# A change to a kernel

A Trainium2 kernel in Tile. Each change is traced through the code before it is run; then its result is given, and at the end why.

## The inputs

From the reference program:

~~~python
D_MODEL = 1024
BATCH = 1
SEQ = 1024
DEPTH = 1
DEC_BATCH = 8
DEC_SEQ = 16
PAST_LEN = 2048
CHUNK = 64
HEAD_DIM = 64
H_A = 8
H_B = 8
W_A = H_A * HEAD_DIM
W_B = H_B * HEAD_DIM
BAND_CHUNKS = 8
BAND_PAST = BAND_CHUNKS * CHUNK
BAND_LEN = BAND_PAST + CHUNK
MAX_REL = 128
Q_BLOCK = 128
PLE_DIM = 256
PEER_HEADS = 8
PEER_DK = 128
N_KEYS = 128
N_EXPERTS = N_KEYS * N_KEYS
PEER_TOPK = 16
PEER_TOKEN_BLOCK = 256
RMS_EPS = 1e-6
FORGET_BIAS_INIT = 3.0
IN_W = 3 * W_A + H_A + 3 * W_B + 2 * D_MODEL
IN_SPLITS = [int(s) for s in np.cumsum([W_A, W_A, W_A, H_A, W_B, W_B, W_B, D_MODEL])]
kernel_name = "fox_chunkband_peer_streaming_encoder"
~~~

The reference program's inputs, by name, type and shape:

~~~text
x_prompt: float32 [1, 1024, 1024]
x_sample: float32 [8, 16, 1024]
cache_a_k: float32 [1, 8, 2048, 8, 64]
cache_a_v: float32 [1, 8, 2048, 8, 64]
cache_a_logf: float32 [1, 8, 2048, 8]
cache_b_k: float32 [1, 8, 512, 8, 64]
cache_b_v: float32 [1, 8, 512, 8, 64]
p_prompt: float32 [1, 1, 1024, 256]
p_sample: float32 [1, 8, 16, 256]
g_mix: float32 [1, 1024]
w_in: float32 [1, 1024, 5128]
b_f: float32 [1, 8]
qn_a: float32 [1, 64]
kn_a: float32 [1, 64]
qn_b: float32 [1, 64]
kn_b: float32 [1, 64]
rel_bias_b: float32 [1, 8, 257]
w_up_a: float32 [1, 512, 1024]
w_up_b: float32 [1, 512, 1024]
w_out: float32 [1, 1024, 1024]
g_ffn: float32 [1, 1024]
peer_wq: float32 [1, 1024, 1024]
peer_subkeys: float32 [1, 8, 2, 128, 64]
peer_u: float32 [1, 16384, 1024]
peer_v: float32 [1, 16384, 1024]
g_ple: float32 [1, 1024]
w_ple_gate: float32 [1, 1024, 1024]
w_ple_proj: float32 [1, 256, 1024]
~~~

## The kernel

This version passes the check below. Parts that the changes do not touch are left out, as marked.

~~~python
# ... lines 1 to 5 stand in the diff
from concourse.masks import make_identity
F32 = mybir.dt.float32
F32R = mybir.dt.float32r
BF = mybir.dt.bfloat16
I32 = mybir.dt.int32
U32 = mybir.dt.uint32
AF = mybir.ActivationFunctionType
OP = mybir.AluOpType
AX = mybir.AxisListType
PSUM = bass.MemoryType.PSUM
P = 128
D = 1024
NT = 9
# ... lines 19 to 45 stand in the diff
        return stack.enter_context(tc.tile_pool(name=name, bufs=bufs, reuse_waits="tile", **kw))
    const = pool(top, "const")
    dram = pool(top, "dram", space=bass.MemoryType.DRAM)
    psb = psz = pss = None
    wide = [0]
    def psum(stack, nb, ns, w):
        nonlocal psb, psz, pss
        psb = pool(stack, f"psb{w}", nb, space=PSUM)
        psz = pool(stack, f"psz{w}", 2, space=PSUM)
        pss = pool(stack, f"pss{w}", ns, space=PSUM)
        wide[0] = w
    def sbank(name):
        return pss.tile([P, wide[0]], F32, tag="s2", name=name)
    small = pool(top, "small", SM)
    gat = steps = None
# ... lines 61 to 72 left out
    m_diag = const.tile([P, P], BF, name="m_diag")
    m_corner = const.tile([P, 64], BF, name="m_corner")
    nc.vector.memset(m_corner[0:64, :], 0.0)
    nc.vector.memset(m_corner[64:128, :], BIG)
    m_new = [const.tile([P, P], BF, name=f"m_new{s}") for s in range(2)]
    m_blk = [const.tile([P, P], BF, name=f"m_blk{s}") for s in range(2)]
    sel_p = const.tile([P, 8, P], F32R, name="sel_p")
# ... lines 80 to 83 left out
    def const_loads():
        nc.sync.dma_start(qn, I["qn"])
        nc.vector.tensor_scalar(qn, qn, -0.125, None, op0=OP.mult)
        nc.sync.dma_start(kn, I["kn"].rearrange("(o a) c -> o a c", o=1).broadcast_to([P, 2, P]))
        nc.sync.dma_start(bfv, I["b_f"].rearrange("(o a) -> o a", o=1).broadcast_to([P, 8]))
        nc.sync.dma_start(rb0, I["rb0"].rearrange("(o a) -> o a", o=1).broadcast_to([P, 8]))
# ... lines 90 to 92 left out
    fr = ExitStack()
    act = pool(fr, "act")
    wst = whl = lo_eng = None
    wmax = [512]
    def wpools(stack, name, w, ns, nh):
        nonlocal wst, whl
        wmax[0] = w
        wst = pool(stack, f"wst{name}", ns)
        whl = pool(stack, f"whl{name}", nh)
    carry = act.tile([40, 1], F32, name="carry")
    cP = act.tile([P, 1024], F32R, name="cP")
    ones = act.tile([P, 1], F32, name="ones")
    nc.vector.memset(ones, 1.0)
    def setup_masks(dec):
        sel_s = dec.tile([P, 8, P], F32R, name="sel_s", bufs=1)
        def tmp(name):
            return dec.tile([P, 512], F32, tag="kc", name=name, bufs=KC)
        zero = tmp("zero")[:, 0:P]
        nc.vector.memset(zero, 0.0)
        one = tmp("one")
        nc.vector.memset(one, 1.0)
        def keep(out, in_, pattern, fill, base, cm):
            nc.gpsimd.affine_select(out, in_, pattern=pattern, compare_op=OP.is_ge, fill=fill,
                                    base=base, channel_multiplier=cm)
        z = zero
        f = tmp("f")[:, 0:P]
        keep(f, z, [[-1, P]], BIG, 0, 1)
        nc.vector.tensor_copy(m_diag, f)
        z3 = z.rearrange("p (b j) -> p b j", j=16)
        for s in range(2):
            mk = tmp(f"mk{s}")
            a, b_, c, d_ = (mk[:, P * k:P * k + P] for k in range(4))
            a3, b3, c3, d3 = (x.rearrange("p (b j) -> p b j", j=16) for x in (a, b_, c, d_))
            keep(b3, z3, [[-32, 8], [0, 16]], BIG, 128 * s, 1)
            keep(b3, b3, [[32, 8], [0, 16]], BIG, 31 - 128 * s, -1)
            nc.vector.tensor_copy(m_blk[s], b_)
            keep(a3, b3, [[-32, 8], [-1, 16]], BIG, 128 * s, 1)
            keep(c3, z3, [[-32, 8], [-1, 16]], BIG, 128 * s - 16, 1)
            keep(d3, z3, [[32, 8], [0, 16]], BIG, 15 - 128 * s, -1)
            nc.vector.tensor_tensor(c, c, d_, op=OP.min)
            nc.vector.tensor_tensor(a, a, c, op=OP.max)
            nc.vector.tensor_copy(m_new[s], a)
        for q in range(2):
            t1 = tmp(f"t1{q}").rearrange("p (h c) -> p h c", h=4)
            t2 = tmp(f"t2{q}").rearrange("p (h c) -> p h c", h=4)
            o3 = one.rearrange("p (h c) -> p h c", h=4)
            for t, off in ((t1, 4 * q), (t2, 32 + 4 * q)):
                keep(t, o3, [[-1, 4], [0, P]], 0.0, -off, 1)
                keep(t, t, [[1, 4], [0, P]], 0.0, off, -1)
            nc.vector.tensor_tensor(sel_p[:, 4 * q:4 * q + 4, :], t1, t2, op=OP.add)
        for q in range(2):
            t1 = tmp(f"t1{q}s").rearrange("p (h c) -> p h c", h=4)
            t2 = tmp(f"t2{q}s").rearrange("p (h c) -> p h c", h=4)
            for t, off in ((t1, 0), (t2, 64)):
                for u in range(2):
                    for s in range(2):
                        v = t[:, 2 * u + s, :].rearrange("p (b h i) -> p b h i", b=4, h=2)
                        o4 = one[:, 0:P].rearrange("p (b h i) -> p b h i", b=4, h=2)
                        base = off + 32 * s + 2 * (2 * q + u)
                        keep(v, o4, [[-8, 4], [-1, 2], [0, 16]], 0.0, -base, 1)
                        keep(v, v, [[8, 4], [1, 2], [0, 16]], 0.0, base, -1)
            nc.vector.tensor_tensor(sel_s[:, 4 * q:4 * q + 4, :], t1, t2, op=OP.add)
        return sel_s
    def wload(src, nk, w, name, extra=None, eng=None):
        out = []
        tot = w + (8 if extra is not None else 0)
        for k0 in range(0, nk, 2):
            n = min(2, nk - k0)
            st = wst.tile([P, 2, wmax[0]], F32, tag="st", name=f"{name}s{k0}")
            nc.sync.dma_start(st[:, 0:n, 0:w], src[:, k0:k0 + n, :])
            if extra is not None:
                nc.sync.dma_start(st[:, 0:n, w:tot], extra[:, k0:k0 + n, :])
            hi = whl.tile([P, 2, wmax[0]], F32R, tag="hi", name=f"{name}h{k0}")
            lo = whl.tile([P, 2, wmax[0]], F32R, tag="lo", name=f"{name}l{k0}")
            nc.scalar.copy(hi[:, 0:n, 0:tot], st[:, 0:n, 0:tot])
            (eng or lo_eng).tensor_tensor(lo[:, 0:n, 0:tot], st[:, 0:n, 0:tot], hi[:, 0:n, 0:tot].bitcast(F32), op=OP.subtract)
            for j in range(n):
                out.append((hi[:, j, 0:tot], lo[:, j, 0:tot]))
        return out
    def mm3(out, lh, ll, ws, a=0, b=None, first=True, last=True):
        nk = len(ws)
        for k, (wh, wl) in enumerate(ws):
            nc.tensor.matmul(out, lh[:, k, :], wh[:, a:b], start=first and k == 0, stop=False)
            nc.tensor.matmul(out, lh[:, k, :], wl[:, a:b], start=False, stop=False)
            nc.tensor.matmul(out, ll[:, k, :], wh[:, a:b], start=False, stop=last and k == nk - 1)
    def rstd_of(ss, n, w, name):
        r = small.tile([P, 8], F32, tag="rstd", name=f"{name}r")
        nc.vector.tensor_scalar(r[:, 0:w], ss, 1.0 / n, EPS, op0=OP.mult, op1=OP.add)
        nc.gpsimd.tensor_tensor(r[:, 0:w], r[:, 0:w], half[:, 0:w], op=OP.pow)
        return r[:, 0:w]
    def transposed(aT, row, s0, name, scale=None):
        aTh, aTl = aT
        for q in range(2):
# ... lines 186 to 189 left out
            oh = aTh[:, 4 * q:4 * q + 4, s0:s0 + P]
            ol = aTl[:, 4 * q:4 * q + 4, s0:s0 + P]
            if scale is None:
# ... lines 193 to 197 left out
    def norm_phase(g, tiles, aT):
        rs = ExitStack()
        row = pool(rs, f"row{g}", 2, **({"side": "right"} if g == 0 else {}))
        xs = []
        for t in tiles:
            xs.append(row.tile([P, D], F32, tag="x", name=f"x{t}", bufs=len(tiles) if g == 0 else 2))
            nc.sync.dma_start(xs[-1], I["x"][t * P:(t + 1) * P, :])
            if len(xs) == 1:
                gm = row.tile([P, D], F32, name=f"gm{g}", bufs=1)
                nc.sync.dma_start(gm, I["gv"][0:1, :].broadcast_to([P, D]))
        if g == 0:
            const_loads()
        for n, t in enumerate(tiles):
            x = xs[n]
            sq = row.tile([P, D], F32, tag="sq", name=f"sq{t}")
            ss = small.tile([P, 8], F32, tag="ss", name=f"ss{t}")
            nc.scalar.activation(sq, x, AF.Square, accum_out=ss[:, 0:1])
            r = rstd_of(ss[:, 0:1], D, 1, f"n1{t}")
            nc.vector.scalar_tensor_tensor(sq, x, r, gm, op0=OP.mult, op1=OP.mult)
            transposed(aT, sq, n * P, f"n1{t}")
        rs.close()
    def attention_phase(g, tiles, aT, yT):
        st = ExitStack()
        nts = len(tiles)
        aTh, aTl = aT
        npr = max([t + 1 for t in tiles if t != TS] + [0])
        slot = {t: t for t in range(npr)}
        slot[TS] = npr
        WK = npr * P
        pmax[0] = WK
        wpools(st, f"u{g}", 392, 2, NH[g])
        at = pool(st, f"at{g}", 2)
        dec = pool(st, f"dec{g}", 2) if TS in tiles else None
        if dec is not None:
            with tc.high_priority(offset=SETUP):
                decode.sel = setup_masks(dec)
        fl = at.tile([P, nts, 8], F32, name=f"fl{g}", bufs=1)
        pending = []
# ... lines 236 to 242 stand in the diff
            if hi > 0:
                lo = 0 if br == 0 else max(0, hi - 4)
                if lo < hi:
                    nc.sync.dma_start(kT[:, lo * P:hi * P], kT_d[u, :, lo * P:hi * P])
                    nc.sync.dma_start(vU[:, lo:hi, :], v_d[u, :, lo:hi, :])
            Dn = None
            if br == 1:
                Dn = at.tile([P, 2, 256], F32, tag="Dn", name=f"Dn{g}{u}")
                nc.sync.dma_start(Dn, I["biasP"][u - 4])
                for h in range(2):
# ... lines 253 to 255 left out
                    nc.vector.memset(Dn[0:64, h, 192:256], BIG)
            return ws, kT, vU, Dn
        def project(u, n, t, ws, kT, vU, Dn):
            br = u // 4
            nm = f"{g}{u}{t}"
            z = zbank(f"z{nm}")
            w = 392 if u == UNITS[0] else 384
# ... lines 263 to 269 stand in the diff
            r = rstd_of(ss[:, 0:4], 64, 4, f"kq{nm}")
            nc.vector.tensor_tensor(kq.rearrange("p (h c) -> p h c", h=4), z[:, 0:256].rearrange("p (h c) -> p h c", h=4),
                                    r.unsqueeze(2).broadcast_to([P, 4, 64]), op=OP.mult)
            nc.vector.tensor_tensor(kq[:, 0:P], kq[:, 0:P], kn[:, br, :], op=OP.mult)
            vt = vU[:, slot[t], :]
            nc.scalar.copy(vt, z[:, 256:384])
            if br == 0:
                rows = slice(t * P, (t + 1) * P)
                ko, vo, cu = O["kA"], O["vA"], u
            elif t >= 4:
                rows = slice((t - 4) * P, (t - 3) * P)
                ko, vo, cu = O["kB"], O["vB"], u - 4
            else:
                ko = None
            if ko is not None:
                nc.sync.dma_start(ko[rows, cu * P:(cu + 1) * P], kq[:, 0:P])
                nc.sync.dma_start(vo[rows, cu * P:(cu + 1) * P], vt)
# ... lines 287 to 293 stand in the diff
                nc.scalar.copy(kTs, tp[:, 0:P])
                q4 = qp.rearrange("p a c -> p (a c)").rearrange("p (b h i) -> p b h i", b=8, h=2)
                for h in range(2):
                    s = slice(64 * h, 64 * h + 64)
                    nc.scalar.activation(q4[s, :, h, :], tp[s, P:2 * P].rearrange("p (b i) -> p b i", i=16),
                                         AF.Copy, scale=qn[s, br:br + 1])
                pending.append(decode(u, br, qp, kTs, vU[:, slot[TS], :], n, at, dec, yT))
            else:
                nc.scalar.copy(kT[:, t * P:(t + 1) * P], tp[:, 0:P])
                for h in range(2):
                    s = slice(64 * h, 64 * h + 64)
                    nc.scalar.activation(qp[s, h, :], tp[s, P:2 * P], AF.Copy, scale=qn[s, br:br + 1])
                if g < len(GROUPS) - 1:
                    nc.sync.dma_start(kT_d[u, :, t * P:(t + 1) * P], kT[:, t * P:(t + 1) * P])
                    nc.sync.dma_start(v_d[u, :, t, :], vt)
                pending.append([lambda: prompt(g, u, br, t, n, qp, kT, vU, Dn, at, yT)])
        def order(p):
            if TS not in tiles:
# ... lines 312 to 319 stand in the diff
            pending.clear()
            for n, t in enumerate(tiles):
                project(u, n, t, *unit)
                if u != UNITS[0]:
                    for f in last[n]:
                        f()
            last = order(list(pending))
            if u == UNITS[0]:
                logf(g, tiles, fl, at, dec)
        for l in last:
            for f in l:
                f()
        return st
    def logf(g, tiles, fl, at, dec):
        n = len(tiles)
        a = fl.rearrange("p n h -> p (n h)")
        w = n * 8
        l = [at.tile([P, 40], F32, name=f"lg{g}{i}", bufs=1) for i in range(6)]
# ... lines 338 to 340 left out
        nc.vector.tensor_scalar(w_, u_, 1.0, None, op0=OP.add)
        nc.vector.tensor_scalar(d_, w_, -1.0, None, op0=OP.add)
        nc.scalar.activation(w_, w_, AF.Ln)
        nc.vector.tensor_scalar(e_, d_, 0.0, None, op0=OP.is_equal)
        nc.vector.tensor_tensor(d_, d_, e_, op=OP.add)
# ... lines 346 to 349 left out
        nc.vector.tensor_tensor(t_, t_, e_, op=OP.add)
        nc.vector.tensor_scalar(w_, a, 0.0, None, op0=OP.min)
        l40 = at.tile([P, n, 40], F32, name=f"l40{g}", bufs=1)
# ... lines 353 to 357 left out
        lT = at.tile([P, pmax[0] // P, P], F32, tag="pT", name=f"lT{g}", bufs=PB[pmax[0] > 512]) if pmax[0] // P >= n else None
        lT = at.tile([P, n, P], F32, name=f"lT{g}", bufs=1) if lT is None else lT
        lT = lT[0:40, 0:n, :]
        for i, t in enumerate(tiles):
# ... lines 362 to 364 left out
        for i, t in enumerate(tiles):
            nc.sync.dma_start(O["lf"][:, t * P:(t + 1) * P], lT[0:8, i, :])
        pt = [t for t in tiles if t != TS]
        if pt:
            i0 = tiles.index(pt[0])
            c0, c1 = pt[0] * P, (pt[-1] + 1) * P
            if c0 == 0:
                nc.vector.memset(cP.bitcast(F32), 0.0)
            c32 = at.tile([P, pmax[0]], F32, tag="p", name=f"c32{g}", bufs=PB[pmax[0] > 512])[0:40, 0:c1 - c0]
# ... lines 374 to 380 stand in the diff
        if TS in tiles:
            i = tiles.index(TS)
            nc.sync.dma_start(lf_d, lT[0:8, i, :])
            cs = dec.tile([P, 2176], F32, tag="N", name="cs")
            for q in range(2):
                nc.sync.dma_start(cs[64 * q:64 * q + 64, 0:2048], I["lfA"])
                nc.sync.dma_start(cs[64 * q:64 * q + 64, 2048:2064], lf_d.rearrange("h (b i) -> b h i", i=16))
            nc.vector.tensor_tensor_scan(cs[:, 0:2064], ones.broadcast_to([P, 2064]), cs[:, 0:2064], 0.0, op0=OP.mult, op1=OP.add)
            cS = dec.tile([P, 2064], F32R, name="cS", bufs=1)
# ... lines 390 to 393 left out
    def softmax_rows(N, n, nmin, at, name):
        p = at.tile([P, pmax[0]], F32, tag="p", name=f"p{name}", bufs=PB[pmax[0] > 512])
# ... lines 396 to 400 left out
    def prompt(g, u, br, t, n, qp, kT, vU, Dn, at, yT):
        nm = f"{g}{u}{t}"
        nk = t + 1 if br == 0 else min(t, 4) + 1
        k0 = t + 1 - nk
        W = nk * P
        po = bank(f"po{nm}")
        both = W <= 512 and wide[0] == 1024
        for h in range(2):
# ... lines 409 to 411 left out
            for c0 in range(0, W, 512):
                c1 = min(W, c0 + 512)
                last = c1 == W
                rhs = kT[:, k0 * P + c0:k0 * P + c1]
                if br == 0:
                    nc.tensor.matmul(N[:, c0:c1], qp[:, h, :], rhs, start=True, stop=False)
                    nc.tensor.matmul(N[:, c0:c1], sel_p[:, 2 * u + h, :], cP[:, c0:c1], start=False, stop=not last)
                    if last:
                        nc.tensor.matmul(N[:, W - P:W], ident_b, m_diag, start=False, stop=True)
                else:
                    corner = nk == 5 and c0 == 0
                    nc.tensor.matmul(N[:, c0:c1], qp[:, h, :], rhs, start=True, stop=not corner)
# ... lines 424 to 426 left out
            if br == 0:
                nc.vector.tensor_reduce(mn[:, 0:1], N[:, 0:W], axis=AX.X, op=OP.min)
                m = mn[:, 0:1]
            else:
# ... lines 431 to 433 left out
                nc.vector.tensor_tensor_reduce(N[:, W - v:W], N[:, W - v:W], Dn[:, h, 256 - v:256], 1.0,
                                               mn[:, 0:1] if W > v else 3.0e38, OP.add, OP.min, mn[:, 1:2])
                m = mn[:, 1:2]
            p = softmax_rows(N[:, 0:W], W, m, at, f"{nm}{h}")
            pT = at.tile([P, pmax[0] // P, P], F32, tag="pT", name=f"pT{nm}{h}", bufs=PB[pmax[0] > 512])
# ... lines 439 to 447 left out
        nc.scalar.copy(yT[:, u, n * P:(n + 1) * P], po[:, 0:P])
    def decode(u, br, qp, kTs, vU, n, at, dec, yT):
        uu = u % 4
        L = 2048 if br == 0 else 512
        nj = L // P
        nk = nj + 1
        W = L + P
        q3 = qp.rearrange("p a c -> p (a c)").rearrange("p (b q) -> p b q", b=8)
        state = {}
        def scores(s):
# ... lines 458 to 479 left out
            for q in range(nch + 1):
                w = 512 if q < nch else P
                ps = sbank(f"S{nm}{q}")[:, 0:w]
                if br == 0:
# ... lines 484 to 487 left out
                    nc.tensor.matmul(ps, decode.sel[:, 2 * uu + s, :], rc, start=True, stop=False)
                if q == nch:
                    nc.tensor.matmul(ps, ident_b, (m_new if br == 0 else m_blk)[s], start=br == 1, stop=False)
                for b4 in range(4):
                    rhs = kc[b4][q] if q < nch else kTs
                    nc.tensor.matmul(ps[32 * b4:32 * b4 + 32, :], q3[:, 4 * s + b4, :], rhs,
                                     start=br == 1 and q < nch, stop=True)
                if br == 0:
# ... lines 496 to 505 left out
            if br == 0:
                nc.vector.tensor_reduce(mn[:, 6:7], mn[:, 0:nch + 1], axis=AX.X, op=OP.min)
            sm = small.tile([P, 2], F32, tag="smd", name=f"sm{nm}", bufs=3)
            nc.scalar.activation(N[:, 0:W], N[:, 0:W], AF.Exp, bias=mn[:, 6:7] if br == 0 else mn[:, 0:1],
# ... lines 510 to 512 left out
        def outputs(s):
            nm = f"d{u}{s}"
            N, sm = state[s]
            pT = dec.tile([P, 17, P], F32, tag="pT", name=f"pT{nm}", bufs=1)
# ... lines 517 to 523 left out
            for j0 in range(0, nk, 4):
                vcs = []
                for b4 in range(4):
# ... lines 527 to 529 left out
                    vc = dec.tile([P, 4, P], F32, tag="kc", name=f"vc{nm}{b4}{j0}", bufs=KC)
                    nc.sync.dma_start(vc, I["vA" if br == 0 else "vB"][4 * s + b4, uu, :, j0:j0 + 4, :])
# ... lines 532 to 537 left out
            ob = dec.tile([P, P], F32, tag="ob", name=f"ob{nm}")
# ... lines 539 to 541 left out
            for h in range(2):
                src = yd[64 * h:64 * h + 64, 0:P].rearrange("p (b h i) -> p b h i", b=4, h=2)[:, :, h, :]
                dst = yT[64 * h:64 * h + 64, u, n * P + 64 * s:n * P + 64 * s + 64].rearrange("p (b i) -> p b i", i=16)
                nc.scalar.copy(dst, src)
        return [lambda: scores(0), lambda: scores(1), lambda: outputs(0), lambda: outputs(1)]
    h1_d = [dram.tile([P, D], F32, name=f"h1_d{t}") for t in range(NT)]
    n2_d = [dram.tile([P, D], F32, name=f"n2_d{t}") for t in range(NT)]
    rt_d = [dram.tile([3, P, P], F32, name=f"rt_d{t}") for t in range(NT)]
    DT = list(DENSE)
    TD = len(DT) * P
    NC = TD // 64
    G_d = dram.tile([NC, P, P, 64], F32, name="G_d")
    h2_d = [dram.tile([P, D], F32, name=f"h2_d{t}") for t in range(NT)]
    ge_d = dram.tile([len(PRE), P, TD], F32, name="ge_d")
    def merge_phase(g, tiles, ym, aT, yT):
        st = ExitStack()
# ... lines 558 to 564 stand in the diff
        for cg in range(2):
# ... lines 566 to 572 stand in the diff
                    zp = zbank(f"zg{g}{cg}{br}{t}")
                    mm3(zp, aTh[:, :, ns], aTl[:, :, ns], ws)
                    tg = mg.tile([P, 512], F32, tag="tg", name=f"tg{g}{cg}{br}{t}", bufs=3)
                    nc.scalar.activation(tg, zp, AF.Tanh, scale=0.5)
                    pu = bank(f"pu{g}{cg}{br}{t}")
                    for k in range(4):
                        nc.tensor.matmul(pu, yT[:, 4 * br + k, ns], up[:, k, :], start=k == 0, stop=k == 3)
                    if br == 0:
                        nc.vector.scalar_tensor_tensor(mrow[n][:, cs], tg, 1.0, pu, op0=OP.add, op1=OP.mult)
                    else:
                        nc.vector.scalar_tensor_tensor(tg, tg, 1.0, pu, op0=OP.add, op1=OP.mult)
                        nc.vector.tensor_tensor(mrow[n][:, cs], mrow[n][:, cs], tg, op=OP.add)
        for n, t in enumerate(tiles):
            transposed(aT, mrow[n], n * P, f"mt{g}{t}", scale=0.5)
        m1.close()
        ym.close()
        wpools(st, f"o{g}", 512, 2, 6)
        mg = pool(st, f"mh{g}", 2)
        gf = mg.tile([P, D], F32, name=f"gf{g}", bufs=1)
        nc.sync.dma_start(gf, I["gv"][1:2, :].broadcast_to([P, D]))
        for cg in range(2):
            cs = slice(cg * 512, cg * 512 + 512)
            ws = wload(I["wout"][cg], 8, 512, f"wo{g}{cg}")
            for n, t in enumerate(tiles):
                ns = slice(n * P, n * P + P)
                xr = mg.tile([P, 512], F32, tag="xr", name=f"xr{g}{cg}{t}", bufs=3)
                nc.sync.dma_start(xr, I["x"][t * P:(t + 1) * P, cs])
                zp = zbank(f"zo{g}{cg}{t}")
                mm3(zp, aTh[:, :, ns], aTl[:, :, ns], ws)
                nc.vector.tensor_tensor(mrow[n][:, cs], zp, xr, op=OP.add)
        for n, t in enumerate(tiles):
            nc.sync.dma_start(h1_d[t], mrow[n])
            n2 = mg.tile([P, D], F32, tag="n2", name=f"n2{g}{t}", bufs=4)
            ss = small.tile([P, 8], F32, tag="ss", name=f"ss2{t}")
            nc.scalar.activation(n2, mrow[n], AF.Square, accum_out=ss[:, 0:1])
            r = rstd_of(ss[:, 0:1], D, 1, f"n2{t}")
            nc.vector.scalar_tensor_tensor(n2, mrow[n], r, gf, op0=OP.mult, op1=OP.mult)
            nc.sync.dma_start(n2_d[t], n2)
            transposed(aT, n2, n * P, f"n2t{g}{t}")
        st.close()
    def route_phase(g, tiles, aT, first=None):
        r2s = ExitStack()
        aTh, aTl = aT
        r2 = pool(r2s, f"r2{g}", 1, side="right")
        st = ExitStack()
        wpools(st, f"q{g}", 512, 2, 3)
        rt = pool(st, f"rt{g}", 2)
        if first is not None:
            first()
        iota16 = r2.tile([P, 1, 16], BF, name=f"iota16{g}")
        nc.gpsimd.iota(iota16, pattern=[[0, 1], [1, 16]], base=0, channel_multiplier=0,
# ... lines 624 to 626 left out
        for p in range(2):
            nc.sync.dma_start(skbd[64 * p:64 * p + 64, :, P * p:P * p + P], I["sk"][p])
        nts = len(tiles)
        T = nts * P
        nsp = -(-T // 512)
        Nw = T // nsp
        tops = [r2.tile([P, 16, 16], F32, name=f"tops{g}{n}") for n in range(nts)]
        topi = [r2.tile([P, 16, 16], mybir.dt.uint16, name=f"topi{g}{n}") for n in range(nts)]
        for h in range(8):
            sg = wst.tile([P, 8, P], F32, tag="st", name=f"wq{g}{h}s")
            nc.sync.dma_start(sg, I["wq"][h])
            hi = whl.tile([P, 8, P], F32R, tag="hi", name=f"wq{g}{h}h")
            lo = whl.tile([P, 8, P], F32R, tag="lo", name=f"wq{g}{h}l")
            nc.scalar.copy(hi, sg)
            lo_eng.tensor_tensor(lo, sg, hi.bitcast(F32), op=OP.subtract)
            qT = rt.tile([P, T], F32, tag="qT", name=f"qT{g}{h}")
            for s in range(nsp):
                c = slice(s * Nw, (s + 1) * Nw)
                ps = zbank(f"qp{g}{h}{s}")
# ... lines 646 to 650 left out
            for n, t in enumerate(tiles):
# ... lines 652 to 655 left out
                with tc.high_priority(offset=MID[g]):
# ... lines 657 to 659 left out
        st.close()
        res = {}
        with tc.high_priority(offset=MID[g]):
            for n, t in enumerate(tiles):
                res[t] = route_tile(r2, iota16, tops[n], topi[n], f"{g}{t}", t)
        return r2s, res
# ... lines 666 to 671 left out
    def route_tile(rt, iota16, tops, topi, nm, t):
        s4 = tops.rearrange("p (h q) k -> p h q k", q=2)
        cs = rt.tile([P, 8, 80], F32, tag="cs", name=f"cs{nm}")
        s1, s2 = s4[:, :, 0, :], s4[:, :, 1, :]
        nc.vector.tensor_tensor(cs[:, :, 0:64].rearrange("p h (a b) -> p h a b", b=8),
                                s1[:, :, 0:8].unsqueeze(3).broadcast_to([P, 8, 8, 8]),
                                s2[:, :, 0:8].unsqueeze(2).broadcast_to([P, 8, 8, 8]), op=OP.add)
        nc.vector.tensor_tensor(cs[:, :, 64:72], s1[:, :, 0:1].broadcast_to([P, 8, 8]), s2[:, :, 8:16], op=OP.add)
        nc.vector.tensor_tensor(cs[:, :, 72:80], s1[:, :, 8:16], s2[:, :, 0:1].broadcast_to([P, 8, 8]), op=OP.add)
# ... lines 681 to 685 left out
        sm = small.tile([P, 8], F32, tag="gs", name=f"gs{nm}", bufs=2)
        nc.vector.tensor_tensor(gt, bv, bv[:, :, 0:1].broadcast_to([P, 8, 16]), op=OP.subtract)
        nc.scalar.activation(gt, gt, AF.Exp)
        nc.vector.tensor_reduce(sm, gt, axis=AX.X, op=OP.add)
# ... lines 690 to 703 left out
        nc.vector.scalar_tensor_tensor(tt, c, -1.0, e9, op0=OP.add, op1=OP.mult)
        nc.vector.tensor_tensor(r, r, tt, op=OP.add)
# ... lines 706 to 708 left out
        nc.vector.tensor_tensor(ab[:, 1, :], tt, e8, op=OP.add)
# ... lines 710 to 713 left out
        for q in range(2):
            for hf in range(2):
                hs = slice(64 * hf, 64 * hf + 64)
                oh = rt.tile([P, 64, 16], BF, tag="oh", name=f"oh{nm}{q}{hf}", bufs=2)
                nc.scalar.copy(oh, ab[:, q, hs].unsqueeze(2).broadcast_to([P, 64, 16]))
                nc.vector.tensor_tensor(oh, oh, iota16.broadcast_to([P, 64, 16]), op=OP.is_equal)
                o4 = oh.rearrange("p (h k) a -> p h k a", h=4)
                nc.vector.tensor_tensor(o4, o4, i4[:, 4 * hf:4 * hf + 4, q, :].unsqueeze(2).broadcast_to([P, 4, 16, 16]),
                                        op=OP.mult)
                for w in (8, 4, 2):
                    nc.vector.tensor_tensor(oh[:, :, 0:w], oh[:, :, 0:w], oh[:, :, w:2 * w], op=OP.add)
                nc.vector.tensor_tensor(ij[:, q, hs], oh[:, :, 0], oh[:, :, 1], op=OP.add)
        if t in DENSE:
# ... lines 727 to 734 stand in the diff
    def gather_steps(tiles, res):
        for t in tiles:
            gi, gg = res[t]
            n2 = gat.tile([P, D], F32, tag="gn2", name=f"gn2{t}", bufs=1)
            nc.sync.dma_start(n2, n2_d[t])
            ya = gat.tile([P, D], F32, tag="gya", name=f"gya{t}", bufs=1)
            nc.sync.dma_start(ya, h1_d[t])
            hid = gat.tile([P, P], F32, tag="hid", name=f"hid{t}", bufs=1)
            for k in range(2 * P):
                r = gat.tile([P, D], F32, tag="ring", name=f"{'uv'[k // P]}{t}_{k % P}", bufs=RING)
                kk = k % P
                nc.gpsimd.indirect_dma_start(out=r, out_offset=None, in_=I["pu" if k < P else "pv"],
                                             in_offset=bass.IndirectOffsetOnAxis(ap=gi[:, kk:kk + 1], axis=0))
                if k < P:
                    nc.vector.scalar_tensor_tensor(r, r, 1.0, n2, op0=OP.mult, op1=OP.mult, accum_out=hid[:, kk:kk + 1])
                else:
                    nc.vector.scalar_tensor_tensor(ya, r, hid[:, kk:kk + 1], ya, op0=OP.mult, op1=OP.add)
                if k == P - 1:
                    nc.scalar.activation(hid, hid, AF.Gelu_apprx_tanh)
                    nc.vector.tensor_tensor(hid, hid, gg, op=OP.mult)
                if k == 2 * P - 1:
                    nc.sync.dma_start(h2_d[t], ya)
                yield
    def gathers(n, after=None):
        with ExitStack() as e:
            e.enter_context(tc.high_priority(offset=LOW))
            if after is not None:
                e.enter_context(tc.issue_after(after.ins))
            for _ in range(n):
                next(steps, None)
    def ple_phase(hp, gtiles, dtiles, yacc, aTd):
        st = ExitStack()
        ga = pool(st, "pga", side="right")
        pl = pool(st, "pl", 2)
        wpools(st, "p", 512, 2, 5)
        TG = len(gtiles) * P
        aTg = (ga.tile([P, 8, TG], F32R, name="aTgh"), ga.tile([P, 8, TG], F32R, name="aTgl"))
        gp = pl.tile([P, D], F32, name="gp", bufs=1)
        nc.sync.dma_start(gp, I["gv"][2:3, :].broadcast_to([P, D]))
        wpp = pl.tile([P, 2, 2, 512], F32, name="wpp", bufs=1)
        nc.sync.dma_start(wpp, I["wpp"].rearrange("c p k n -> p c k n"))
        items = []
        for n, t in enumerate(gtiles):
            items.append((t, n, aTg, None))
        for n, t in enumerate(dtiles):
            items.append((t, n, aTd, yacc[n]))
        for t, n, aT, h2 in items:
            if h2 is None:
                h2 = hp.tile([P, D], F32, tag="s", name=f"h2{t}", bufs=3)
                nc.sync.dma_start(h2, h2_d[t])
            n3 = hp.tile([P, D], F32, tag="s", name=f"n3{t}", bufs=3)
            ss = small.tile([P, 8], F32, tag="ss", name=f"ss3{t}")
            nc.scalar.activation(n3, h2, AF.Square, accum_out=ss[:, 0:1])
            r = rstd_of(ss[:, 0:1], D, 1, f"n3{t}")
            nc.vector.scalar_tensor_tensor(n3, h2, r, gp, op0=OP.mult, op1=OP.mult)
            transposed(aT, n3, n * P, f"n3t{t}")
        for cg in range(2):
            cs = slice(cg * 512, cg * 512 + 512)
            ws = wload(I["wpg"][cg], 8, 512, f"wp{cg}")
            for t, n, aT, h2 in items:
                ns = slice(n * P, n * P + P)
                pT = pl.tile([P, 2, P], F32, tag="pT", name=f"ppT{cg}{t}")
                nc.sync.dma_start(pT, I["pT"][:, :, t * P:(t + 1) * P])
                if h2 is None:
                    hr = pl.tile([P, 512], F32, tag="hr", name=f"hr{cg}{t}")
# ... lines 800 to 802 left out
                zp = zbank(f"zp{cg}{t}")
                mm3(zp, aT[0][:, :, ns], aT[1][:, :, ns], ws)
                tg = pl.tile([P, 512], F32, tag="tg", name=f"tgp{cg}{t}")
                nc.scalar.activation(tg, zp, AF.Tanh, scale=0.5)
                pp = bank(f"pp{cg}{t}")
                for k in range(2):
                    nc.tensor.matmul(pp, pT[:, k, :], wpp[:, cg, k, :], start=k == 0, stop=k == 1)
# ... lines 810 to 813 left out
    def expand_phase():
        st = ExitStack()
        ex = pool(st, "ex", 2)
        W = 8
        iota = ex.tile([P, W, P], BF, name="iota", bufs=1)
        nc.gpsimd.iota(iota, pattern=[[0, W], [1, P]], base=0, channel_multiplier=0, allow_small_or_imprecise_dtypes=True)
        iota_i = ex.tile([P, P, W], BF, name="iota_i", bufs=1)
        nc.gpsimd.iota(iota_i, pattern=[[1, P], [0, W]], base=0, channel_multiplier=0, allow_small_or_imprecise_dtypes=True)
# ... lines 822 to 832 left out
        ready = prepare(DT[0])
        for n, t in enumerate(DT):
            rb, gT = ready
            for c0 in range(0, P, W):
# ... lines 837 to 856 left out
                if c0 == 64 and n + 1 < len(DT):
                    ready = prepare(DT[n + 1])
                if c0 % 64 == 64 - W:
                    nc.sync.dma_start(G_d[2 * n + c0 // 64], stage)
        st.close()
    nsp = -(-TD // 512)
    Nw = TD // nsp
    def split(out_h, out_l, src, eng):
        nc.scalar.copy(out_h, src)
        return eng.tensor_tensor(out_l, src, out_h.bitcast(F32), op=OP.subtract)
    def hidden(dn, ge, j, n2h, n2l, eng, pre=False):
        us = dn.tile([P, D], F32, tag="s", name=f"us{j}", bufs=3).rearrange("p (k i) -> p k i", k=8)
        nc.sync.dma_start(us, I["uT"][j])
        uh = dn.tile([P, 8, P], F32R, tag="uh", name=f"uh{j}")
        ul = dn.tile([P, 8, P], F32R, tag="ul", name=f"ul{j}")
        split(uh, ul, us, eng)
# ... lines 873 to 877 left out
        for k in range(8):
            for q, (a, b) in enumerate(((uh, n2h), (uh, n2l), (ul, n2h))):
# ... lines 880 to 882 left out
        for sp in range(nsp):
            nc.scalar.activation(ge[:, sp * Nw:(sp + 1) * Nw], ps[sp][:, 0:Nw], AF.Gelu_apprx_tanh)
    def hidden_phase(dn, n2h, n2l):
        with tc.high_priority(offset=FILL):
            for q, j in enumerate(PRE):
                ge = dn.tile([P, TD], F32, tag="ge", name=f"gp{j}")
                hidden(dn, ge, j, n2h, n2l, nc.gpsimd, True)
                nc.sync.dma_start(ge_d[q], ge)
    def dense_phase(hp, yacc, n2h, n2l):
        st = ExitStack()
        dn = pool(st, "dn", 2)
        GR = 4
        def weights(j):
# ... lines 896 to 899 left out
            ge = hp.tile([P, TD], F32, tag="ge", name=f"ge{j}")
            if j in PRE:
                nc.sync.dma_start(ge, ge_d[PRE.index(j)])
            else:
                hidden(hp, ge, j, n2h, n2l, nc.vector)
            ge3 = ge.rearrange("p (c t) -> p c t", t=64)
# ... lines 906 to 912 stand in the diff
            nc.sync.dma_start(vs, I["pv"][j * P:(j + 1) * P, :])
            vh = dn.tile([P, D], F32R, tag="vh", name=f"vh{j}", bufs=4)
            vl = dn.tile([P, D], F32R, tag="vl", name=f"vl{j}", bufs=4)
            split(vh, vl, vs, nc.vector)
            return vh, vl
        def down(grp, jn):
            for n in range(len(DT)):
                ns = slice(n * P, n * P + P)
                py = sbank(f"py{jn}{n}")
                for q, (vh, vl, wh, wl) in enumerate(grp):
                    a, z = q == 0, q == len(grp) - 1
                    for hf in range(2):
                        c = slice(512 * hf, 512 * hf + 512)
                        nc.tensor.matmul(py[:, c], wh[:, ns], vh[:, c], start=a, stop=False)
                        nc.tensor.matmul(py[:, c], wh[:, ns], vl[:, c], start=False, stop=False)
                        nc.tensor.matmul(py[:, c], wl[:, ns], vh[:, c], start=False, stop=z)
                nc.vector.tensor_tensor(yacc[n], yacc[n], py, op=OP.add)
        ws = [weights(0)]
        for j in range(0, P, GR):
# ... lines 932 to 936 left out
            if j == 0:
                for n, t in enumerate(DT):
                    nc.sync.dma_start(yacc[n], h1_d[t])
            down([v + w for v, w in zip(vs, ws)], j)
            ws = ws[GR:]
        st.close()
    def drain(g, tiles, aT):
        ym = ExitStack()
# ... lines 945 to 1002 stand in the diff
    "b_f": (8,), "rb0": (8,), "biasP": (4, 128, 2, 256), "biasS": (8, 16, 528), "lfA": (64, 2048),
    "kA": (8, 4, 128, 2048), "vA": (8, 4, 128, 16, 128), "kB": (8, 4, 128, 512), "vB": (8, 4, 128, 4, 128),
    "wg": (2, 128, 8, 1024), "wup": (2, 128, 8, 512), "wout": (2, 128, 8, 512), "wq": (8, 128, 8, 128),
    "sk": (2, 64, 8, 128), "wpg": (2, 128, 8, 512), "wpp": (2, 128, 2, 512), "pT": (128, 2, 1152),
    "pu": (16384, 1024), "pv": (16384, 1024), "uT": (128, 128, 8, 128),
}
OUTS = {"y": (1152, 1024), "kA": (1152, 512), "vA": (1152, 512), "lf": (8, 1152), "kB": (640, 512), "vB": (640, 512)}
def layout(i):
    import numpy as np
# ... lines 1012 to 1015 left out
    for br in range(2):
        o = 0 if br == 0 else 1544
# ... lines 1018 to 1038 left out
    out = {
        "x": x, "gv": np.stack([a["g_mix"][0], a["g_ffn"][0], a["g_ple"][0]]),
        "wu": np.stack(units), "wfl": w[:, 1536:1544].reshape(8, 128, 8).transpose(1, 0, 2),
# ... lines 1042 to 1059 left out
def kernel(**inputs):
    import numpy as np
    import concourse.bacc as bacc
    from concourse.bass_utils import run_bass_kernel_spmd
# ... lines 1064 to 1071 left out
    with tile.TileContext(nc, schedule_with_timeline_sim=True) as tc:
        build(tc, ins, outs)
# ... lines 1074 to 1085 left out
~~~

## The check

Each version is built for the chip and then run in the instruction-level simulator with its race detector on. The run must end, and the outputs must be finite and agree with the reference within bounds. A version can fail by a data race, a semaphore race, a deadlock, NaN or inf, wrong values, a read of memory that it has not written, or a refusal by the build. The simulator fills memory that was never written with NaN and refuses most reads of bytes that still belong to an earlier tile. Tile gives a tile its slot at its first write; tiles of one tag take their slots in the order in which the code first writes them, while other ready work may be reordered; a deadlock over slots is found when the kernel is built.

## Change 1, to the kernel above

~~~diff
--- before.py
+++ after.py
@@ -1,5 +1,5 @@
-import math
 from contextlib import ExitStack
+from itertools import chain
 import concourse.bass as bass
 import concourse.tile as tile
 from concourse import mybir
@@ -19,27 +19,26 @@
 TS = 8
 BIG = 1.0e30
 EPS = 1e-6
-GROUPS = ([8, 0, 1, 2], [3, 4, 5, 6, 7])
-DENSE = (3, 4, 5, 6, 7)
+GROUPS = ([0, 1], [8, 2, 3], [4, 5, 6, 7])
+DENSE = (4, 5, 6, 7)
 PRE = tuple(range(3, 128, 4)) + tuple(range(1, 128, 32))
-KC = 15
+KC = 10
 NP = 4
 SM = 6
 PB = (2, 2)
 SETUP = -1500
 SC = 3
-NH = (6, 5)
+NH = (6, 5, 5)
 RING = 4
 GD = 2
 SR = 2
 UNITS = (4, 0, 1, 5, 2, 6, 3, 7)
 LOW = -1000000
-G0 = 400
-G1 = 5
-G2 = 5
+GA = 512
+GB = 300
 FILL = -300000
-MID = (-500000, 0)
-def build(tc, I, O, dbg=None, stop=None):
+MID = (-500000, -500000, 0)
+def build(tc, I, O):
     nc = tc.nc
     top = ExitStack()
     def pool(stack, name, bufs=1, **kw):
@@ -236,7 +235,7 @@
         def load_unit(u):
             br = u // 4
             ws = wload(I["wu"][u], 8, 384, f"wu{g}{u}", extra=I["wfl"] if u == UNITS[0] else None,
-                       eng=nc.vector if (u == UNITS[0]) == (g == 0) else None) if g == 0 else wload(I["wu"][u], 8, 384, f"wu{g}{u}", extra=I["wfl"] if u == UNITS[0] else None, eng=nc.gpsimd if u in UNITS[0:NP] else None)
+                       eng=(nc.vector if u == UNITS[0] else nc.gpsimd) if g == 0 else nc.gpsimd if u in UNITS[0:NP] else nc.vector)
             kT = at.tile([P, WK], F32, tag="kT", name=f"kT{g}{u}")
             vU = at.tile([P, npr + (TS in tiles), P], F32, tag="vU", name=f"vU{g}{u}")
             hi = min(x for x in tiles if x != TS)
@@ -263,7 +262,7 @@
             mm3(z[:, 0:w], aTh[:, :, n * P:(n + 1) * P], aTl[:, :, n * P:(n + 1) * P], ws)
             if u == UNITS[0]:
                 nc.vector.tensor_tensor(fl[:, n, :], z[:, 384:392], bfv, op=OP.add)
-            kq = at.tile([P, 256], F32, tag="kq", name=f"kq{nm}", bufs=3 if g == 0 else 2)
+            kq = at.tile([P, 256], F32, tag="kq", name=f"kq{nm}", bufs=3 if TS in tiles else 2)
             ss = small.tile([P, 8], F32, tag="ss", name=f"ssz{nm}")
             for h in range(4):
                 nc.scalar.activation(kq[:, 64 * h:64 * h + 64], z[:, 64 * h:64 * h + 64], AF.Square, accum_out=ss[:, h:h + 1])
@@ -287,7 +286,7 @@
             tp = bank(f"tp{nm}")
             nc.tensor.transpose(tp[:, 0:P], kq[:, 0:P], ident)
             nc.tensor.transpose(tp[:, P:2 * P], kq[:, P:2 * P], ident)
-            qp = at.tile([P, 2, P], F32, tag="qp", name=f"qp{nm}", bufs=2 * nts if g == 0 else nts + 1)
+            qp = at.tile([P, 2, P], F32, tag="qp", name=f"qp{nm}", bufs=2 * nts if TS in tiles else nts + 1)
             nc.gpsimd.memset(qp, 0.0)
             if t == TS:
                 kTs = at.tile([P, P], F32, tag="kTs", name=f"kTs{nm}")
@@ -312,8 +311,7 @@
                 return p
             d = p[tiles.index(TS)]
             r = [x for i, x in enumerate(p) if i != tiles.index(TS)]
-            out = [[d[0]], [r[0][0], d[1]], [r[1][0], d[2]], [r[2][0], d[3]]]
-            return out
+            return [[d[0]], [r[0][0], d[1]], [r[1][0], d[2], d[3]]]
         last = []
         for u in UNITS:
             unit = load_unit(u)
@@ -374,7 +372,7 @@
             nc.vector.tensor_tensor_scan(c32, ones[0:40, :].broadcast_to([40, c1 - c0]),
                                          lT[:, i0:i0 + len(pt), :].rearrange("p n c -> p (n c)"),
                                          0.0 if c0 == 0 else carry, op0=OP.mult, op1=OP.add)
-            if g == 0:
+            if g < len(GROUPS) - 1:
                 nc.vector.tensor_copy(carry, c32[:, c1 - c0 - 1:c1 - c0])
             nc.scalar.copy(cP[0:40, c0:c1], c32)
             nc.vector.tensor_tensor(cP[32:40, c0:c1], c32[32:40, :], cP[32:40, c0:c1].bitcast(F32), op=OP.subtract)
@@ -558,7 +556,7 @@
         aTh, aTl = aT
         mr = pool(st, f"mr{g}", 1, side="right")
         m1 = ExitStack()
-        wpools(m1, f"m{g}", 512, 2, 6 if g == 0 else 5)
+        wpools(m1, f"m{g}", 512, 2, 6 if g < 2 else 5)
         mg = pool(m1, f"mg{g}", 2)
         nts = len(tiles)
         mrow = [mr.tile([P, D], F32, name=f"mr{g}{n}", bufs=1) for n in range(nts)]
@@ -566,7 +564,7 @@
             cs = slice(cg * 512, cg * 512 + 512)
             for br in range(2):
                 ws = wload(I["wg"][cg, :, :, br * 512:br * 512 + 512], 8, 512, f"wg{g}{cg}{br}")
-                up = mg.tile([P, 4, 512], F32, tag="up", name=f"up{g}{cg}{br}", bufs=2 if g == 0 else 1)
+                up = mg.tile([P, 4, 512], F32, tag="up", name=f"up{g}{cg}{br}", bufs=2 if g < 2 else 1)
                 nc.sync.dma_start(up, I["wup"][cg, :, 4 * br:4 * br + 4, :])
                 for n, t in enumerate(tiles):
                     ns = slice(n * P, n * P + P)
@@ -727,8 +725,8 @@
             for k, src in enumerate((ij[:, 0, :], ij[:, 1, :], gt.rearrange("p h k -> p (h k)"))):
                 nc.sync.dma_start(rt_d[t][k], src)
             return None
-        gi = gat.tile([P, P], I32, tag="gi", name=f"gi{t}", bufs=4)
-        gg = gat.tile([P, P], F32, tag="gg", name=f"gg{t}", bufs=4)
+        gi = gat.tile([P, P], I32, tag="gi", name=f"gi{t}", bufs=5)
+        gg = gat.tile([P, P], F32, tag="gg", name=f"gg{t}", bufs=5)
         nc.vector.scalar_tensor_tensor(gi, ij[:, 1, :], 128.0, ij[:, 0, :], op0=OP.mult, op1=OP.add)
         nc.vector.tensor_copy(gg, gt.rearrange("p h k -> p (h k)"))
         return gi, gg
@@ -906,7 +904,7 @@
             nc.vector.tensor_tensor(ge3, ge3, gj, op=OP.mult)
             wh = dn.tile([P, TD], F32R, tag="wh", name=f"wh{j}", bufs=5)
             wl = dn.tile([P, TD], F32R, tag="wl", name=f"wl{j}", bufs=5)
-            gathers(G1 if j in PRE else G2, split(wh, wl, ge, nc.vector))
+            gathers((j + 1) * left[0] // P - j * left[0] // P, split(wh, wl, ge, nc.vector))
             return wh, wl
         def values(j):
             vs = dn.tile([P, D], F32, tag="s", name=f"vs{j}", bufs=SR)
@@ -945,58 +943,54 @@
         ypp = pool(ym, f"yt{g}")
         yT = ypp.tile([P, 8, len(tiles) * P], F32, name=f"yT{g}")
         attention_phase(g, tiles, aT, yT).close()
-        if stop == "att":
-            for n, t in enumerate(tiles):
-                nc.sync.dma_start(dbg["yT"][:, :, t * P:(t + 1) * P], yT[:, :, n * P:(n + 1) * P])
-            ym.close()
-            return
         merge_phase(g, tiles, ym, aT, yT)
     def pair(stack, g, n, **kw):
         p = pool(stack, f"aT{g}", **kw)
         return tuple(p.tile([P, 8, n * P], F32R, name=f"aT{q}{g}") for q in "hl")
-    A, B = GROUPS
-    lo_eng = nc.gpsimd
+    GT = [t for g in GROUPS for t in g if t not in DENSE]
+    gs = ExitStack()
+    gat = pool(gs, "gat", side="right")
+    steps = iter(())
+    left = [2 * P * len(GT) - GA - GB]
+    held = ExitStack()
+    aT = None
     p0 = ExitStack()
     psum(p0, 3, 3, 512)
-    s0 = ExitStack()
-    aT0 = pair(s0, 0, len(A))
-    norm_phase(0, A, aT0)
-    drain(0, A, aT0)
-    p0.close()
-    psum(top, 2, 2, 1024)
-    lo_eng = nc.vector
-    s1 = ExitStack()
-    aT1 = pair(s1, 1, len(B), side="right")
-    if stop is None or stop == "full":
-        sg = ExitStack()
-        gat = pool(sg, "gat", side="right")
-        r2s, res = route_phase(0, A, aT0, lambda: norm_phase(1, B, aT1))
-        r2s.close()
-        s0.close()
-        steps = gather_steps(A, res)
-        gathers(G0)
-    else:
-        s0.close()
-        norm_phase(1, B, aT1)
-    drain(1, B, aT1)
+    for g, tiles in enumerate(GROUPS):
+        last = g == len(GROUPS) - 1
+        if last:
+            p0.close()
+            psum(top, 2, 2, 1024)
+        lo_eng = nc.gpsimd if g < 2 else nc.vector
+        mine = ExitStack()
+        new = pair(mine, g, len(tiles), side="right" if g % 2 else "left")
+        if g == 0:
+            norm_phase(g, tiles, new)
+        else:
+            r2s, res = route_phase(g - 1, GROUPS[g - 1], aT, lambda: norm_phase(g, tiles, new))
+            r2s.close()
+            held.close()
+            steps = chain(steps, gather_steps(GROUPS[g - 1], res))
+            gathers(GA if g == 1 else GB)
+        held, aT = mine, new
+        drain(g, tiles, aT)
+    de = ExitStack()
+    hs = ExitStack()
+    hp = pool(hs, "hp", 2)
+    r2s, res = route_phase(2, GROUPS[2], aT)
+    hidden_phase(hp, *aT)
+    r2s.close()
+    expand_phase()
+    dp = pool(de, "dp")
+    yacc = [dp.tile([P, D], F32, name=f"yacc{t}") for t in DT]
+    dense_phase(hp, yacc, *aT)
+    gathers(9999)
+    gs.close()
+    ple_phase(hp, GT, DT, yacc, aT)
+    de.close()
+    hs.close()
+    held.close()
     fr.close()
-    if stop is None or stop == "full":
-        de = ExitStack()
-        hs = ExitStack()
-        hp = pool(hs, "hp", 2)
-        r2s, res = route_phase(1, B, aT1)
-        hidden_phase(hp, *aT1)
-        r2s.close()
-        expand_phase()
-        dp = pool(de, "dp")
-        yacc = [dp.tile([P, D], F32, name=f"yacc{t}") for t in DT]
-        dense_phase(hp, yacc, *aT1)
-        gathers(9999)
-        sg.close()
-        ple_phase(hp, A, DT, yacc, aT1)
-        de.close()
-        hs.close()
-    s1.close()
     top.close()
 INS = {
     "x": (1152, 1024), "gv": (3, 1024), "wu": (8, 128, 8, 384), "wfl": (128, 8, 8), "qn": (128, 2), "kn": (2, 128),
~~~

### Trace

1. The diff, hunk by hunk.
- Imports: `math` goes, `chain` comes.
- Constants: `GROUPS` becomes `([0, 1], [8, 2, 3], [4, 5, 6, 7])`, `DENSE` loses tile 3, `KC` falls from 15 to 10, and `NH` and `MID` get three entries. `GA`, `GB` replace `G0`, `G1`, `G2`. `build` loses `dbg`, `stop`.
- `load_unit`: the engine of the low-part subtract.
- `kq`, `qp`: `bufs` depends on `TS in tiles`.
- `order`: returns three lists.
- `logf`: `carry` is written for every group but the last.
- `merge_phase`: `bufs` for `g < 2`.
- `gi`, `gg`: five slots.
- `weights`: a new gather count.
- Driver: a loop over three groups, with alternating sides for the `aT` pairs and `psum` reopened before the last group.

2. Name checks. `chain` is imported and used in `steps = chain(steps, gather_steps(...))`. `left` is a list set before `dense_phase` runs, so `left[0]` resolves. `NH[g]` and `MID[g]` have indices 0 to 2. `steps` and `gat` are assigned in `build`, where the closures look for them. These close.

3. `order` for group 1, tiles [8, 2, 3]. The index of TS is 0; `d` has four lambdas and `r` has two one-element lists. The result has three lists, and `for f in last[n]` runs n = 0, 1, 2. All four decode parts and both prompts are called. Groups 0 and 2 return `p`, with 2 and 4 entries. This closes.

4. K and V history. In group 1, `hi = min(2, 3) = 2`, so it loads tiles 0 and 1 of `kT_d`. Group 0 stored them because `g < len(GROUPS) - 1` is 0 < 2. In group 2, `hi` is 4; tiles 0 to 3 were stored by groups 0 and 1. WK is 256, 512 and 1024 columns.

5. `carry`. Group 0 has c0 = 0, clears `cP`, scans from 0.0, and copies the last column to `carry`. Group 1 starts from `carry` at c0 = 256 and rewrites it since 1 < 2. Group 2 starts at c0 = 512. The condition is right for three groups.

6. Gather counts. GT is [0, 1, 8, 2, 3], so 5 × 256 = 1280 steps. GA = 512 uses up tiles 0 and 1; GB = 300 begins group 1's 768; `left[0]` is 468. The differences of `j * 468 // 128` telescope from j = 0 to 127 to 468. `gathers(9999)` would drain any rest. Five `gi` and five `gg` slots hold all five sparse tiles.

7. PSUM. `p0` holds 3 + 2 + 3 banks at width 512 (2 KiB each), which is 8. After `p0.close()`, the second set holds 2 + 2 and two tiles of 1024 fp32, two banks each, which is again 8. The Trainium skill gives 8 banks per partition. This fits.

8. Pool nesting. `gat` is lowest on the right. aT0 is left, aT1 is right, aT2 is left. In `route_phase(0)`, `r20` opens above aT1 on the right and closes first; the row pool on the left closes inside `first()`. `held.close()` then closes aT0. In iteration 2, `r21` lies above aT1 and closes before it. At the tail, `dp` lies above `hp`, and both lie above aT2; `fr` closes after `held`. The order is consistent. A total cannot be formed because the pools have left-out lines.

9. What used to come with tile 8 being in group 0? The attention phase has `dec = pool(st, f"dec{g}", 2) if TS in tiles else None`, then `if dec is not None:` and `decode.sel = setup_masks(dec)`. `setup_masks` does more than make the decode selector. It holds `nc.vector.tensor_copy(m_diag, f)`, the writes of `m_new[s]` and `m_blk[s]`, and `nc.vector.tensor_tensor(sel_p[:, 4 * q:4 * q + 4, :], t1, t2, op=OP.add)`. Before the change, group 0 contained 8, so these were traced ahead of every prompt tile.

10. After the change, for g = 0, tiles = [0, 1]: `TS in tiles` is false, `dec` is None, and `setup_masks` is not called. Does anything in group 0 read those masks? The first unit is 4 (br 1); with tiles 0 and 1, `nk` is at most 2, so `corner` is false. The second unit is 0. Its projects queue `prompt(0, 0, 0, t, ...)`, and those prompts are called while unit 1 is projected.

11. By hand for u = 0, t = 0, h = 0: nk = 1, W = 128, c0 = 0, c1 = 128, and `last` is true. The second matmul is `nc.tensor.matmul(N[:, c0:c1], sel_p[:, 2 * u + h, :], cP[:, c0:c1], start=False, stop=not last)` with `sel_p[:, 0, :]` as stationary operand. The third is `nc.tensor.matmul(N[:, W - P:W], ident_b, m_diag, start=False, stop=True)`. Both read const tiles, and both are reached for t = 1 and for units 1, 2 and 3 as well.

12. Could another line have written them? The printed constants memset only `m_corner`; `m_diag` and `sel_p` are only declared there. Four lines after `sel_p` are left out, but the passing code writes the whole of both tiles in `setup_masks`, and no changed line writes either one. `const_loads` shows loads of `qn`, `kn`, `bfv` and `rb0` only, with three lines unseen. No printed writer precedes the reads.

13. Could `tc.high_priority(offset=SETUP)` pull group 1's `setup_masks` ahead of group 0's prompts? Dependencies are tracked from the order in which instructions are traced. The group 0 matmuls are traced first, so the later mask writes are ordered after those reads. Priority only chooses among ready work and cannot turn that edge round. `setup_masks` also takes its temporaries from `dec1`, a pool opened only after group 0's attention pools closed.

14. What do the reads meet? `const` has `bufs=1` and was opened first, so its bytes belong to no earlier tile. At the first `sel_p` read no write has been made, and a tile gets its slot only at its first write. The event is therefore a read of memory never written. If it were let through to the simulator, the bytes of `sel_p` and `m_diag` would hold the NaN fill.

15. Remaining place: `decode` runs only in group 1, where `setup_masks` is traced before its uses, so `decode.sel`, `m_new` and `m_blk` are in order. The `KC` cut to 10: `setup_masks` takes `kc` tiles in order, and `zero` is last read in the `s` loop, four tiles after it. `one` is the second `kc` tile and is read until the last `keep` with `o4`. After it come f, mk0, mk1, four for `sel_p` and four for `sel_s`: 1 + 2 + 4 + 4 = 11 tiles. With ten slots, tile 12 takes the slot of tile 2.

16. Step 15 counts further: tiles are zero(1), one(2), f(3), mk0(4), mk1(5), t1/t2 for q = 0, 1 (6 to 9), and t1/t2 for the s variant (10 to 13). Tile 12, `t1` for q = 1, is first written by `keep(v, o4, ...)`, which itself reads `one` (tile 2) while needing tile 2's slot. Its release waits on all accessors of `one`, including that same instruction. That is a cyclic slot wait, a second certain fault. With 15 slots the 13 tiles fitted.

17. Ranking. The slot cycle is in group 1 and is met while the kernel is built, during scheduling. The unwritten mask read is in group 0, earlier in the program. If a read of an unwritten tile is refused in the build, it comes first; if it shows only in simulation, the build's deadlock comes before it. The printed lines do not settle whether the builder objects to the read. The reads of `sel_p` and `m_diag` come earlier both in tracing and in scheduling order, and a tile read with no slot has no address to lower to. The forecast is therefore the read of unwritten memory, with the slot deadlock as the close alternative.

Verdict before the run: it reads memory that it has not written, or goes out of bounds (chance of passing: 2 in 100).

### Result

The version read memory that it had not written, or went out of bounds.

~~~text
RuntimeError: Attempt to read data for sbuf tensor sel_p_80 (id: 15) accessed memory that's uninitialized
~~~

## Trying a fix

Steps 9 to 12 found it: `sel_p_80` in the message is `sel_p`, read by group 0's prompts before any write. Splitting `setup_masks` supplies both.

~~~diff
--- before.py
+++ after.py
@@ -104,5 +104,4 @@
     nc.vector.memset(ones, 1.0)
     def setup_masks(dec):
-        sel_s = dec.tile([P, 8, P], F32R, name="sel_s", bufs=1)
         def tmp(name):
             return dec.tile([P, 512], F32, tag="kc", name=name, bufs=KC)
@@ -140,4 +139,13 @@
                 keep(t, t, [[1, 4], [0, P]], 0.0, off, -1)
             nc.vector.tensor_tensor(sel_p[:, 4 * q:4 * q + 4, :], t1, t2, op=OP.add)
+    def setup_sel(dec):
+        sel_s = dec.tile([P, 8, P], F32R, name="sel_s", bufs=1)
+        def tmp(name):
+            return dec.tile([P, 512], F32, tag="kc", name=name, bufs=KC)
+        one = tmp("one_s")
+        nc.vector.memset(one, 1.0)
+        def keep(out, in_, pattern, fill, base, cm):
+            nc.gpsimd.affine_select(out, in_, pattern=pattern, compare_op=OP.is_ge, fill=fill,
+                                    base=base, channel_multiplier=cm)
         for q in range(2):
             t1 = tmp(f"t1{q}s").rearrange("p (h c) -> p h c", h=4)
@@ -228,7 +236,11 @@
         at = pool(st, f"at{g}", 2)
         dec = pool(st, f"dec{g}", 2) if TS in tiles else None
+        if g == 0:
+            mp = pool(st, "mp")
+            with tc.high_priority(offset=SETUP):
+                setup_masks(mp)
         if dec is not None:
             with tc.high_priority(offset=SETUP):
-                decode.sel = setup_masks(dec)
+                decode.sel = setup_sel(dec)
         fl = at.tile([P, nts, 8], F32, name=f"fl{g}", bufs=1)
         pending = []
~~~

Group 0 now traces the writes of `sel_p`, `m_diag`, `m_new` and `m_blk` ahead of its first prompt. Its setup takes 1 + 1 + 1 + 2 + 4 = 9 `kc` tiles and group 1's takes 1 + 4 = 5, both within ten slots, so neither reuses one. The new pool adds 20 KiB per partition to group 0, which lacks the `dec` pool and keeps only 256 key columns. A fault in later, left-out decode lines remains the main risk. Chance of passing: 83 in 100.

The patched version passed the check.

The run confirms that writing the masks in group 0 cures the fault (not run on a chip). It keeps the three groups. It costs a second `one` tile and a pool `mp` that stays open through group 0's attention. `m_new` and `m_blk`, first read in group 1, were moved along with the others; the run does not prove that moving them was necessary.

## Why change 1 failed

The rule that decides is that a matmul's read of bytes never written is refused; it comes from the check. Before the change, `GROUPS = ([8, 0, 1, 2], ...)` made `TS in tiles` true for the first group, so `setup_masks` was traced before any prompt. By the code, a chip would be harmed too (not run): the selection and causal mask would be whatever SBUF held.

The trace in hindsight. The forecast was right. Steps 9 to 12 decided it.

Steps 15 and 16 are false from "tile 12 takes the slot of tile 2" to "a cyclic slot wait, a second certain fault". The 13 tiles are counted correctly, but a new tile takes a slot from the free pool. By tile 11, `zero`, `f`, `mk0` and `mk1` have had their last use in the code, as have the four `sel_p` temporaries, so eight slots besides that of `one` can serve tiles 11 to 13. The message shows a program that ran, so no build deadlock occurred. The patched version does not test this point: its setups draw 9 and 5 `kc` tiles from ten slots.

Step 17's "The slot cycle is in group 1" falls with them. Its "a tile read with no slot has no address to lower to" is false here: `setup_masks` writes `sel_p` in group 1, and by the message the read reached the tensor's memory.

Step 12 leaned on left-out lines; the message settles that they do not write the bytes of `sel_p` that were read.

To carry over. When work groups are reordered or split, check every one-time setup that hangs on a group's membership, and find who writes each shared constant before the first group that reads it.
